# A change to a kernel

A Trainium2 kernel in Tile for eight cores. Each change is traced through the code before it is run; then its result is given, and at the end why.

## The inputs

From the reference program:

~~~python
D_MODEL = 1024
BATCH = 1
SEQ = 256
DEPTH = 2
N_EVEN = (DEPTH + 1) // 2
N_ODD = DEPTH // 2
EPS = 1e-6
CONV_W = 3
HG_HEADS = 4
HG_DK = 128
HG_DV = 128
HG_WIDTH = HG_HEADS * HG_DK
HG_CHUNK = 64
SC_WIDTH = D_MODEL - HG_WIDTH
SC_GROUPS = 8
AB_SIZES = (HG_WIDTH,) * 4 + (SC_WIDTH,) * 3
AB_IN = sum(AB_SIZES)
NSA_HEADS = 16
NSA_KV = 4
NSA_HPG = NSA_HEADS // NSA_KV
NSA_DH = D_MODEL // NSA_HEADS
CMP_LEN = 32
CMP_STRIDE = 16
CMP_HIDDEN = 256
SEL_BLOCK = 64
SEL_TOPN = 16
WINDOW = 512
NSA_QB = 64
NSA_SIZES = (NSA_HEADS * NSA_DH, 3 * NSA_HEADS) + (NSA_KV * NSA_DH,) * 6
NSA_IN = sum(NSA_SIZES)
REL_BUCKETS = 32
REL_MAX_DIST = 1024
D_FF = 2816
kernel_name = 'hybrid_hgrn2_shortconv_nsa_convffn_adaln'
_drawn_inputs = setup_float32
def setup_float32(seed: int = 0) -> dict:
    key = jax.random.key(0)
    keys = iter(jax.random.split(key, 40))
    def nrm(shape, scale):
        return jax.random.normal(next(keys), shape, jnp.float32) * scale
    D = D_MODEL
    return {
        'x': nrm((BATCH, SEQ, D), 1.0),
        'c': nrm((BATCH, D), 1.0),
        'mod_w': nrm((DEPTH, D, 6 * D), 0.5 * D ** -0.5),
        'mod_b': nrm((DEPTH, 6 * D), 0.02),
        'norm_mix_g': 1.0 + nrm((DEPTH, D), 0.02),
        'norm_ffn_g': 1.0 + nrm((DEPTH, D), 0.02),
        'ab_w_in': nrm((N_EVEN, D, AB_IN), D ** -0.5),
        'ab_w_out': nrm((N_EVEN, HG_WIDTH + SC_WIDTH, D), (HG_WIDTH + SC_WIDTH) ** -0.5),
        'hgrn_lb_logits': nrm((N_EVEN + 1, HG_WIDTH), 0.1),
        'hgrn_onorm_g': 1.0 + nrm((N_EVEN, HG_DV), 0.02),
        'sconv_w': nrm((N_EVEN, CONV_W, SC_WIDTH), CONV_W ** -0.5),
        'nsa_w_in': nrm((N_ODD, D, NSA_IN), D ** -0.5),
        'nsa_w_out': nrm((N_ODD, NSA_HEADS * NSA_DH, D), (NSA_HEADS * NSA_DH) ** -0.5),
        'nsa_cmp_pos_k': nrm((N_ODD, CMP_LEN, NSA_DH), 0.02),
        'nsa_cmp_pos_v': nrm((N_ODD, CMP_LEN, NSA_DH), 0.02),
        'nsa_cmp_w1_k': nrm((N_ODD, CMP_LEN * NSA_DH, CMP_HIDDEN), (CMP_LEN * NSA_DH) ** -0.5),
        'nsa_cmp_w2_k': nrm((N_ODD, CMP_HIDDEN, NSA_DH), CMP_HIDDEN ** -0.5),
        'nsa_cmp_w1_v': nrm((N_ODD, CMP_LEN * NSA_DH, CMP_HIDDEN), (CMP_LEN * NSA_DH) ** -0.5),
        'nsa_cmp_w2_v': nrm((N_ODD, CMP_HIDDEN, NSA_DH), CMP_HIDDEN ** -0.5),
        'rel_bias': nrm((REL_BUCKETS, NSA_HEADS), 0.5),
        'ffn_w_up': nrm((DEPTH, D, 2 * D_FF), D ** -0.5),
        'ffn_conv_w': nrm((DEPTH, CONV_W, D_FF), CONV_W ** -0.5),
        'ffn_w_down': nrm((DEPTH, D_FF, D), D_FF ** -0.5),
        'final_norm_g': 1.0 + nrm((D,), 0.02),
    }
def setup_float32(seed=0):
    import zlib
    import numpy as np
    out = dict(_drawn_inputs(seed))
    spreads = {}
    factors = {'norm_mix_g': 5.046,
     'norm_ffn_g': 28.279,
     'hgrn_lb_logits': 4.025,
     'hgrn_onorm_g': 64.0,
     'nsa_cmp_pos_k': 200.0,
     'nsa_cmp_pos_v': 200.0,
     'nsa_cmp_w1_k': 56.801,
     'nsa_cmp_w2_k': 58.605,
     'final_norm_g': 24.775,
     'nsa_cmp_w1_v': 14.307,
     'rel_bias': 64.0,
     'nsa_w_in': 3.348,
     'nsa_w_out': 3.095,
     'nsa_cmp_w2_v': 3.914}
    for name, (base, spread) in spreads.items():
        noise = np.random.default_rng([zlib.crc32(name.encode()), seed]).standard_normal(out[name].shape)
        drawn = base * np.exp(spread * noise) if base else spread * noise
        out[name] = jnp.asarray(drawn.astype(out[name].dtype))
    for name, factor in factors.items():
        out[name] = (out[name] * factor).astype(out[name].dtype)
    return out
def setup_inputs():
    return {k: jnp.asarray(v).astype(jnp.bfloat16) for k, v in setup_float32(0).items()}
~~~

## The kernel

This version passes the check below. Parts that the changes do not touch are left out, as marked.

~~~python
import contextlib
import math
import ml_dtypes
import numpy as np
import concourse.bass as bass
from concourse import mybir
F32 = mybir.dt.float32
BF = mybir.dt.bfloat16
A = mybir.ActivationFunctionType
OP = mybir.AluOpType
AX = mybir.AxisListType
GROUP = [list(range(8))]
ALL = ("core_a", "core_b", "hbm")
HEAD = ("core_a", "core_b")
NEG = -1.0e30
EPS = 1e-6
HG = 8
XH = 262
def input_shard_spec():
    return {
        "c": (None, ALL),
        "mod_w": (None, ALL, None),
# ... lines 23 to 31 left out
def rel_bucket(n):
    n = np.maximum(n, 0)
    big = 16 + (
        np.log(np.maximum(n, 16).astype(np.float32) / np.float32(16)).astype(np.float32)
        / np.float32(math.log(64.0)) * np.float32(16)
    ).astype(np.int32)
    return np.where(n < 16, n, np.minimum(big, 31))
def onehot(dist):
    out = np.zeros((33,) + dist.shape, np.float32)
    idx = np.where(dist >= 0, rel_bucket(dist), 32)
    np.put_along_axis(out, idx[None], 1.0, axis=0)
    return out
# ... lines 44 to 60 left out
def kernel(tc, ins, outs):
    with tc.manual_schedule():
        build(tc, ins, outs)
def build(tc, ins, outs):
# ... lines 65 to 76 left out
    ) as pp, tc.tile_pool(name="dr", bufs=1, space=bass.MemoryType.DRAM) as dr:
        def T(name, shape, dt=F32):
            return sb.tile(list(shape), dt, name=name)
        def TS(name, shape, dt, tag, nbytes):
            base = sb.tile([128, nbytes // 2], BF, name=name, tag=tag)
            n = int(np.prod(shape[1:]))
            ap = base[0 : shape[0], 0 : n * (2 if dt == F32 else 1)]
            if dt == F32:
                ap = ap.bitcast(F32)
            names = "abcd"[: len(shape) - 1]
            if len(names) > 1:
                ap = ap.rearrange(f"p ({' '.join(names)}) -> p {' '.join(names)}", **dict(zip(names, shape[1:])))
            return ap
        cnt = [0]
        def W(shape, dt=F32, tag=None):
            cnt[0] += 1
            return wk.tile(list(shape), dt, name=f"w{cnt[0]}", tag=tag or f"{dt}{shape}")
        def PS(dt=F32):
            cnt[0] += 1
            return pp.tile([128, 512] if dt == F32 else [128, 1024], dt, name=f"p{cnt[0]}", tag="ps")
        def gate(load, after):
            if after is not None:
                tc.add_manual_dep(
                    load.ins,
                    after.ins.name,
                    mybir.DependencyInfo(mybir.DependencyClass.Sync, mybir.DependencyReason.DATA),
                    reason="pace",
                )
            return load
# ... lines 106 to 119 left out
        def load_mod(l, part, after=None):
            o, n = ((0, 2048), (2048, 4096))[part]
            modw[l, part] = sb.tile([128, n], BF, name=f"modw{l}{part}", tag=f"modw{part}")
            for i in range(0, n, 2048):
                gate(
                    sy.dma_start(out=modw[l, part][:, i : i + 2048], in_=ins["mod_w"][l][:, o + i : o + i + 2048]), after
                )
# ... lines 127 to 133 left out
        AS = T("AS", [128, 8, 16])
# ... lines 135 to 138 left out
        def small_loads():
            sy.dma_start(
                out=rows2[0:12, :],
                in_=ins["mod_b"][:].rearrange("l (c n) -> (l c) n", n=1024)[:, bass.ds(spid * 128, 128)],
            )
            sy.dma_start(out=rows2[12:14, :], in_=ins["norm_mix_g"][:, bass.ds(spid * 128, 128)])
            sy.dma_start(out=rows2[17:19, :], in_=ins["hgrn_lb_logits"][:])
            sy.dma_start(out=rows2[20:23, :], in_=ins["sconv_w"][0])
            sy.dma_start(out=rows2[14:16, :], in_=ins["norm_ffn_g"][:])
            sy.dma_start(out=rows2[16:17, :], in_=ins["final_norm_g"][:].unsqueeze(0))
            sy.dma_start(out=pars[:], in_=par_d[bass.ds(spar, 1)].rearrange("a p c -> (a p) c"))
            sy.dma_start(out=ogb[:], in_=ins["hgrn_onorm_g"][:].to_broadcast([128, 128]))
# ... lines 151 to 157 left out
        def load_ab(i, after=None, ks=slice(0, 8)):
            gate(sy.dma_start(out=abw[:, i, ks], in_=aw[:, ks, bass.ds(i * 512 + shead * 128, 128)]), after)
# ... lines 160 to 164 left out
        abo = sb.tile([128, 2, 1024], BF, name="abo", tag="ow")
# ... lines 166 to 196 left out
        FT = [(0, 128), (128, 128), (256, 96)]
        def load_up(l, after=None, part=(0, 1)):
            if 0 in part:
                upw[l] = sb.tile([128, 2, 8, 352], BF, name=f"upw{l}", tag="upw")
            uw = ins["ffn_w_up"][l].rearrange("(k p) n -> p k n", p=128)
            for i in part:
                gate(sy.dma_start(out=upw[l][:, i], in_=uw[:, :, bass.ds(i * 2816 + spid * 352, 352)]), after)
        def load_down(l, after=None, part=(2, 0, 1)):
            if 2 in part:
                dnw[l] = sb.tile([128, 3, 1024], BF, name=f"dnw{l}", tag="dnw")
            for j in part:
                o, n = FT[j]
                gate(sy.dma_start(out=dnw[l][0:n, j], in_=ins["ffn_w_down"][l][o : o + n, :]), after)
# ... lines 210 to 214 left out
        U = [T(f"U{j}", [128, 64 >> j, 4]) for j in range(7)]
# ... lines 216 to 230 left out
        VB, VMG, VFG, VFIN, VLB, VON, VSC = 0, 12, 14, 16, 17, 19, 20
        mods = T("mods", [128, 12])
        def mod_mm(l, part):
            n = (2, 4)[part]
            p = PS()
            for S_ in range(8):
                for a_ in range(n):
                    o = 2 * (S_ * n + a_)
                    c_ = a_ * 1024 + S_ * 128
                    pe.matmul(p[:, o : o + 2], lhsT=modw[l, part][:, c_ : c_ + 128], rhs=chl[:], start=True, stop=True)
            return p
        def mod_red(l, part, p):
            n = (2, 4)[part]
            mp = T(f"mp{l}{part}", [128, 8, n])
            v.tensor_reduce(
                mp[:].rearrange("p s n -> p (s n)"), p[:, 0 : 16 * n].rearrange("p (i c) -> p i c", c=2), AX.X, OP.add
            )
            return mp
        def mod_send(l, part, p, blk, dst, mp=None):
            mp = mp or mod_red(l, part, p)
            cc = blk[0]
            inc = cc.remote_dma_broadcast_einops(dst[:], mp[:], remote_sem=cc.sems[0], rearrange="R p S f -> S p R f")
            return lambda: cc.wait_inc(cc.sems[0], inc, acquire=[dst[:]])
        def mod_sum(l, part, src):
            n = (2, 4)[part]
            i = 6 * l + 2 * part
            t = W([128, n], tag="modt")
            v.tensor_reduce(t[:], src[:].rearrange("p r n -> p n r"), AX.X, OP.add)
            v.tensor_tensor(mods[:, i : i + n], t[:], vec[:, VB + i : VB + i + n], OP.add)
        def scale_cols(dst, sci, gcol):
            v.scalar_tensor_tensor(dst, mods[:, sci : sci + 1], 1.0, vec[:, gcol : gcol + 1], OP.add, OP.mult)
        pw = PS()
        def warm_x(n):
            for i in range(n):
                pe.matmul(pw[:], lhsT=xt[:, 0, 0:128], rhs=xt[:, 0, 0:512], start=True, stop=True)
        pe.matmul(pw[0:1, 0:1], lhsT=mean[:], rhs=mean[:], start=True, stop=True)
        warm_x(5)
        ss = T("ss", [128, 3])
        rt = W([128, 2])
        dg = T("dg", [128, 2, 2, 128], BF)
        sq = W([128, 1024], BF, tag="sqx")
        def sumsq(sl, j, o, on_act):
            if on_act:
                sc.activation(sq[:, sl], xt[:, j, sl], A.Square, scale=1.0 / 32.0, accum_out=ss[:, o : o + 1])
            else:
                v.tensor_tensor_reduce(
                    sq[:, sl], xt[:, j, sl], xt[:, j, sl], 1.0 / 1024.0, EPS, OP.mult, OP.add, ss[:, o : o + 1]
                )
        def diag(j):
            js = slice(j, j + 1)
            gp.tensor_tensor(rt[:, js], ss[:, js], mhalf[:, js], OP.pow)
            v.tensor_scalar(dg[:, j, 0], identb, rt[:, js], None, OP.mult)
            v.scalar_tensor_tensor(dg[:, j, 1], identb, rt[:, js], dg[:, j, 0], OP.mult, OP.subtract)
        sumsq(slice(0, 512), 0, 0, False)
        sumsq(slice(512, 1024), 0, 2, True)
        v.tensor_tensor(ss[:, 0:1], ss[:, 0:1], ss[:, 2:3], OP.add)
        diag(0)
        v.tensor_copy(identf[:], identb)
# ... lines 289 to 298 left out
        v.tensor_reduce(
            as0[:].rearrange("p (a s) -> p s a", a=2), p[:, 0:32].rearrange("p (s a c) -> p s a c", a=2, c=2), AX.X, OP.add
        )
        last = v.tensor_tensor(as0[:], as0[:], b8[:], OP.add)
        inc = cas.remote_dma_broadcast_einops(AS[:], as0[:], remote_sem=cas.sems[0], repeat="R p f -> S p R f")
        loads0(last)
        sumsq(slice(0, 512), 1, 1, False)
        sumsq(slice(512, 1024), 1, 2, True)
        v.tensor_tensor(ss[:, 1:2], ss[:, 1:2], ss[:, 2:3], OP.add)
        diag(1)
        px = [PS() for _ in range(4)]
        def px_mm(k, j):
            for hl in range(2):
                pe.matmul(
                    px[k // 2][:, k % 2 * 256 + j * 128 : k % 2 * 256 + j * 128 + 128],
                    lhsT=xt[:, j, k * 128 : k * 128 + 128],
                    rhs=dg[:, j, hl],
                    start=hl == 0,
                    stop=hl == 1,
                )
# ... lines 319 to 321 left out
        gp.memset(warm_src[:], 1.0)
        cas.wait_inc(cas.sems[0], inc, acquire=[AS[:]])
        opened.close()
        shf = T("shf", [128, 16])
        v.tensor_reduce(shf[:], AS[:].rearrange("p r n -> p n r"), AX.X, OP.add)
        v.tensor_tensor(shf[:, 8:16], shf[:, 8:16], gcol[:], OP.mult)
        g0 = sb.tile([128, 8, 2 * XH], BF, name="g0", tag="gg")
        hi0 = g0[:, :, 2:258]
        lo0 = g0[:, :, 260:516]
        for hl in range(2):
            gp.memset(g0[:, :, 258 * hl : 258 * hl + 2], 0.0)
        def own(k, hl, a, b):
            return g0[:, k, bass.ds(epar * 128 + (258 * hl + a), b - a)]
        for k in range(8):
            xf = sb.tile([128, 256], F32, name=f"xf{k}", tag=f"xf{k % 4}")
            sc.activation(
                xf[:], px[k // 2][:, k % 2 * 256 : k % 2 * 256 + 256], A.Identity, scale=shf[:, 8 + k : 9 + k], bias=shf[:, k : k + 1]
            )
            v.tensor_copy(hi0[:, k], xf[:])
            (gp if k in (1, 3, 5) else v).tensor_tensor(lo0[:, k], xf[:], hi0[:, k], OP.subtract)
        def block(outs, sems, stream):
            stack = contextlib.ExitStack()
            cc = stack.enter_context(tc.collective(replica_groups=GROUP, shared_outs=outs, sems=sems, stream=stream))
            return cc, stack
        def send_pair(name, g, mk, x, a, sh, warms, blk, s0, middle=None):
            cc, stack = blk
            nx = g.shape[3]
            nh = (nx - 2) // 130
            warm(warms[0])
            sends = []
            for hh in range(2):
                mk(hh)
                if hh == 0:
                    for h_ in range(2):
                        send = sb.tile([128, XH], BF, name=f"{name}s{h_}", tag=f"gs{h_}")[:, 0:nx]
                        sv = send[:, 0 : nx - 2].rearrange("p (h n) -> p h n", h=nh)
                        gp.memset(sv[:, :, 129:130], 0.0)
                        gp.tensor_copy(sv[:, 0, 128:129], sh)
                        if nh == 2:
                            gp.tensor_tensor(sv[:, 1, 128:129], sh, sv[:, 0, 128:129], OP.subtract)
                        sends.append((send, sv))
                send, sv = sends[hh]
                xh = x[:, hh * 128 : hh * 128 + 128]
                sq = W([128, 128], tag="sq")
                sc.mul(sv[:, 0, 0:128], xh, a)
                v.tensor_tensor(sq[:], xh, xh, OP.mult)
                p = PS()
                pe.matmul(p[:, 0:1], lhsT=sq[:], rhs=mean[:], start=True, stop=True)
                if nh == 2:
                    v.scalar_tensor_tensor(sv[:, 1, 0:128], xh, a, sv[:, 0, 0:128], OP.mult, OP.subtract)
                v.tensor_scalar(send[:, nx - 2 : nx].bitcast(F32), p[:, 0:1], EPS / 8, None, OP.add)
                inc = cc.remote_dma_broadcast_einops(
                    g[:, hh].bitcast(F32), send.bitcast(F32), remote_sem=cc.sems[s0 + hh], repeat="R p f -> S p R f"
                )
                if middle and hh == 0:
                    middle()
                warm(warms[1 + hh])
            sent = gp.memset(probe[:], 0.0)
            for hh in range(2):
                cc.wait_inc(cc.sems[s0 + hh], inc, acquire=[g[:, hh]])
            stack.close()
            return sent
        def rstd_half(g, hh, rt):
            ms = W([128, 1], tag="ms")
            v.tensor_reduce(ms[:], g[:, hh, :, g.shape[3] - 2 : g.shape[3]].bitcast(F32).rearrange("p r j -> p j r"), AX.X, OP.add)
            gp.tensor_tensor(rt[:, hh : hh + 1], ms[:], mhalf[:, 0:1], OP.pow)
        def rstd_rows(rt, hh, dst):
            p2 = PS()
            pe.matmul(
                p2[:, 0:128], lhsT=rt[:, hh : hh + 1].to_broadcast([128, 128]), rhs=identf[:], start=True, stop=True
            )
            sc.copy(dst, p2[:, 0:128])
        def xr(g, hh, k, hl, a, b):
            return g[:, hh, k, hl * 130 + a : hl * 130 + b]
        def proj(p, wfn, rfn, hls, at=None):
            n = 8 * hls
            i = 0
            for hl in range(hls):
                for k in range(8):
                    if at and i == at[0]:
                        at[1]()
                    pe.matmul(p, lhsT=wfn(k), rhs=rfn(k, hl), start=i == 0, stop=i == n - 1)
                    i += 1
        def proj_tok(p, wfn, lfn, hls):
            n = 8 * hls
            i = 0
            for hl in range(hls):
                for k in range(8):
                    pe.matmul(p, lhsT=lfn(k, hl), rhs=wfn(k), start=i == 0, stop=i == n - 1)
                    i += 1
        yr = TS("yr", [128, 8, 128], F32, "rcv0", 4096)
        gf0 = sb.tile([128, 2, 8, XH], BF, name="gf0", tag="gf")
        m0r = T("m0r", [128, 8, 4])
        blk = block([m0r[:], yr, gf0[:]], 4, "x")
        def a2a(r_, produce, blk, between=None):
            cc, _ = blk
            send = produce()
            inc = cc.remote_dma_broadcast_einops(r_, send, remote_sem=cc.sems[1], rearrange="R p S f -> S p R f")
            if between:
                between()
            cc.wait_inc(cc.sems[1], inc, acquire=[r_])
        probe = T("probe", [128, 1], BF)
        def warm(n):
            p = PS()
            for i in range(n):
                pe.matmul(p[:], lhsT=identb, rhs=warm_src[:], start=True, stop=True)
# ... lines 428 to 470 left out
        def fill(n):
            for o, l_, r_, i in fillers[:n]:
                pe.matmul(o, lhsT=l_, rhs=r_, start=i == 0, stop=i == 15)
            del fillers[:n]
# ... lines 475 to 478 left out
        )
        att = TS("att", [128, 3, 8, 128], F32, "att", 12288)
        KL, QL = att[:, 0], att[:, 1]
        sc.activation(KL[:, 0], z[:, 128:256], A.Identity, scale=lbc[:, 2:3], bias=lbc[:, 1:2])
# ... lines 483 to 497 left out
        def level(j, k_, q_):
            lvp[j] = PS()
            pe.matmul(lvp[j][:, 0:128], lhsT=k_, rhs=q_, start=True, stop=True)
        def merge(j):
            v.copy_predicated(am[:], lvm[:, j].bitcast(mybir.dt.uint16), lvp.pop(j)[:, 0:128])
# ... lines 503 to 513 left out
            def blocks(ap):
                return ap.rearrange("p (b two h) -> p b two h", two=2, h=h)
# ... lines 516 to 538 left out
        at = T("at", [128, 128])
# ... lines 540 to 549 left out
        sq = W([128, 128], tag="sq128")
        ms = W([128, 1], tag="oms")
        sc.activation(sq[:], po[:, 0:128], A.Square, accum_out=ms[:])
        u = W([128, 130], tag="u130")
        v.tensor_tensor(u[:], psv[:, 0:130], gcs[:], OP.mult)
        v.tensor_scalar(ms[:], ms[:], 1.0 / 128.0, EPS, OP.mult, OP.add)
        ort = W([128, 1], tag="ort")
        gp.tensor_tensor(ort[:], ms[:], mhalf[:, 0:1], OP.pow)
        v.tensor_scalar(u[:, 0:2], u[:, 0:2], parf, None, OP.mult)
        y = W([128, 128], tag="y")
        v.tensor_scalar(y[:], u[:, 0:128], vec[:, VSC : VSC + 1], None, OP.mult)
        sg = T("sg", [128, 128])
        sc.activation(sg[:], pg[:, 0:128], A.Silu)
        tap = lambda j: v.scalar_tensor_tensor(
            y[:], u[:, j : j + 128], vec[:, VSC + j : VSC + j + 1], y[:], OP.mult, OP.add
        )
# ... lines 566 to 578 left out
        v.tensor_tensor(ohl[:, 0, 1], pt[:, 0:128], ohl[:, 0, 0], OP.subtract)
        m0wait = mod_send(0, 1, pm0, blk, m0r)
        x0 = T("x0", [128, 256])
        cw = T("cw", [128, 3, 6])
        ws = T("ws", [128, 3, 2])
        fa = T("fa", [128, 2])
        bc = T("bc", [128, 4, 15])
        posT = T("posT", [128, 32], BF)
        bias_row = T("bias_row", [128, 4, 384], BF)
        bias = T("bias", [128, 4, 256], BF)
        skew = dr.tile([128 * 1536], BF, name="skew")
        def side1():
            for h in range(4):
                p = PS()
                pe.matmul(p[:, 0:384], lhsT=rb[:, h : h + 1].to_broadcast([33, 128]), rhs=ohs[:], start=True, stop=True)
                sc.copy(bias_row[:, h], p[:, 0:384])
            pp_ = PS(BF)
            pe.transpose(pp_[:, 0:32], prow[:], identb[0:32, 0:32])
            sc.copy(posT[:], pp_[:, 0:32])
            pbc = PS()
            for n in range(15):
                pe.matmul(pbc[:, n * 4 : n * 4 + 4], lhsT=ohcs[:, n], rhs=rb[:], start=True, stop=True)
            sc.copy(bc[:], pbc[:, 0:60].rearrange("p (n h) -> p h n", h=4))
        def mods0():
# ... lines 603 to 612 left out
            v.tensor_reduce(
                ws[:].rearrange("p j l -> p (j l)"), cw[:].rearrange("p j (l w) -> p (j l) w", w=3), AX.X, OP.add
            )
            m0wait()
            mod_sum(0, 1, m0r)
            scale_cols(fa[:, 0:1], 4, VFG)
            side1()
        def out0():
            nonlocal last
            ys = TS("ys", [128, 8, 128], F32, "snd0", 4096)
            pys = [PS() for _ in range(4)]
            for i, (kk, hl) in enumerate(((1, 0), (1, 1), (0, 0), (0, 1))):
                for S_ in range(8):
                    pe.matmul(
                        pys[S_ // 2][:, S_ % 2 * 128 : S_ % 2 * 128 + 128],
                        lhsT=abo[:, kk, S_ * 128 : S_ * 128 + 128],
                        rhs=ohl[:, kk, hl],
                        start=i == 0 and S_ % 2 == 0,
                        stop=i == 3 and S_ % 2 == 1,
                    )
            for i in range(4):
                dst = ys[:, 2 * i : 2 * i + 2].rearrange("p a b -> p (a b)")
                last = (v.tensor_copy if i % 2 else sc.copy)(dst, pys[i][:, 0:256])
            return ys
        a2a(yr, out0, blk, mods0)
        x1 = T("x1", [128, 256])
        def mixed(y, gcol, xin, xout):
            def mk(hh):
                hs = slice(hh * 128, hh * 128 + 128)
                t = W([128, 128], tag="ysum")
                v.tensor_reduce(t[:], y.rearrange("p (h a) t -> p a t h", a=2)[:, hh], AX.X, OP.add)
                v.scalar_tensor_tensor(xout[:, hs], t[:], mods[:, gcol : gcol + 1], xin[:, hs], OP.mult, OP.add)
            return mk
        def ffn(l, mk, x, name, hls, sdt, warms, blk, g, gnext, more=(), pace=None, mid=None, between=None, side=None):
            rt = T(name + "rt", [128, 2])
            sent = send_pair(name, g, mk, x, fa[:, l : l + 1], mods[:, 6 * l + 3 : 6 * l + 4], warms, blk, 2)
            if pace:
                pace(sent)
            g2 = mods[:, 6 * l + 5 : 6 * l + 6]
            h = sb.tile([128, 3, 2, 256], BF, name=name + "h", tag="ffnh")
            gt = sb.tile([128, 3, 258], F32, name=name + "gt", tag="ffngt")
            bb = T(name + "bb", [128, 3, 2])
            rbc = sb.tile([128, 256], F32, name=name + "rb", tag="rbcf")
            pt = {}
            def up(hh, j):
                o, n = FT[j]
                pt[j] = (PS(), PS())
                for a_, p in enumerate(pt[j]):
                    w_ = 128 if hh else 129
                    proj(
                        p[0:n, 0:w_],
                        lambda k: upw[l][:, a_, k, o : o + n],
                        lambda k, hl: xr(g, hh, k, hl, 0, w_),
                        hls,
                        (6 - 6 * hh if hls == 1 else 0, lambda: rstd_rows(rt, hh, rbc[:, hh * 128 : hh * 128 + 128]))
                        if j == 0 and a_
                        else None,
                    )
            st = {}
            def e1(hh, j):
                o, n = FT[j]
                pgt, pup = pt.pop(j)
                hs = slice(hh * 128, hh * 128 + 128)
                gj = gt[0:n, j, hh * 128 : hh * 128 + 130]
                u = sb.tile([128, 128], F32, name=f"{name}u{hh}{j}", tag=f"ffu{j}")
                v.tensor_tensor(gj[:, 2:130], pgt[0:n, 0:128], rbc[0:n, hs], OP.mult)
                if hls == 2:
                    v.tensor_tensor(u[0:n], pup[0:n, 0:128], rbc[0:n, hs], OP.mult)
                if hh == 0:
                    sc.mul(gj[:, 0:2], pgt[0:n, 128:129].to_broadcast([n, 2]), -1.0)
                c = sb.tile([128, 128], F32, name=f"{name}c{hh}{j}", tag=f"ffc{j}")
                wc = lambda w_: cw[0:n, j, 3 * l + w_ : 3 * l + w_ + 1]
                sc.mul(c[0:n], gj[:, 0:128], wc(0))
                if hh == 0:
                    sc.copy(bb[0:n, j, 1:2], pup[0:n, 128:129])
                    gp.tensor_scalar(bb[0:n, j, 0:1], gj[:, 0:1], ws[0:n, j, l : l + 1], -1.0, OP.mult, OP.mult)
                if hls == 1:
                    sc.copy(u[0:n], pup[0:n, 0:128])
                    gp.tensor_tensor(u[0:n], u[0:n], rbc[0:n, hs], OP.mult)
                st[hh, j] = (n, hs, gj, c, wc, u)
            def e2(hh, j):
                n, hs, gj, c, wc, u = st[hh, j]
                for w_ in (1, 2):
                    v.scalar_tensor_tensor(c[0:n], gj[:, w_ : w_ + 128], wc(w_), c[0:n], OP.mult, OP.add)
                sc.activation(c[0:n], c[0:n], A.Silu, bias=bb[0:n, j, 0:1])
            def e3(hh, j):
                n, hs, gj, c, wc, u = st.pop((hh, j))
                if hls == 2:
                    hf = W([128, 128], tag="ffh")
                    v.scalar_tensor_tensor(hf[0:n], u[0:n], bb[0:n, j, 1:2], c[0:n], OP.add, OP.mult)
                    sc.copy(h[0:n, j, 0, hs], hf[0:n])
                    gp.tensor_tensor(h[0:n, j, 1, hs], hf[0:n], h[0:n, j, 0, hs], OP.subtract)
                else:
                    v.scalar_tensor_tensor(h[0:n, j, 0, hs], u[0:n], bb[0:n, j, 1:2], c[0:n], OP.add, OP.mult)
            def down(hh):
                hs = slice(hh * 128, hh * 128 + 128)
                pd = [PS() for _ in range(4)]
                for j, (o, n) in enumerate(FT):
                    for S_ in range(8):
                        for hl in range(hls):
                            pe.matmul(
                                pd[S_ // 2][:, S_ % 2 * 128 : S_ % 2 * 128 + 128],
                                lhsT=dnw[l][0:n, j, S_ * 128 : S_ * 128 + 128],
                                rhs=h[0:n, j, hl, hs],
                                start=j == 0 and hl == 0 and S_ % 2 == 0,
                                stop=j == 2 and hl == hls - 1 and S_ % 2 == 1,
                            )
                ysd = TS(f"{name}y{hh}", [128, 8, 128], sdt, f"snd{hh}", 4096)
                for i in range(4):
                    dst = ysd[:, 2 * i : 2 * i + 2].rearrange("p a b -> p (a b)")
                    last = (v.tensor_copy if i % 2 and hls == 1 else sc.copy)(dst, pd[i][:, 0:256])
                return ysd, last
            seq = [(hh, j) for hh in range(2) for j in range(3)]
            rcv = [TS(f"{name}r{hh}", [128, 8, 128], sdt, f"rcv{hh}", 4096) for hh in range(2)]
            rstd_half(g, 0, rt)
            more = list(more)
            cc, stack = blk = block(rcv + [gnext] + more, 4 + len(more), "y")
            def ship(hh):
                y, last = down(hh)
                inc = cc.remote_dma_broadcast_einops(
                    rcv[hh], y, remote_sem=cc.sems[len(more) + hh], rearrange="R p S f -> S p R f"
                )
                return inc, last
            for i in range(8):
                if i < 6:
                    up(*seq[i])
                if hls == 1 and i < 6:
                    e1(*seq[i])
                if 0 <= i - 1 < 6:
                    e2(*seq[i - 1])
                if 0 <= i - 2 < 6:
                    e3(*seq[i - 2])
                if hls == 2 and i < 6:
                    e1(*seq[i])
                if i == 0:
                    rstd_half(g, 1, rt)
                if side:
                    side(i, blk)
            ship(0)
            if mid:
                mid()
            inc, last = ship(1)
            if between:
                between(last)
            for hh in range(2):
                cc.wait_inc(cc.sems[len(more) + hh], inc, acquire=[rcv[hh]])
            xn = T(name + "x", [128, 256])
            sums = {}
            def mkn(hh):
                hs = slice(hh * 128, hh * 128 + 128)
                if sdt == BF:
                    if hh == 0:
                        for h_ in range(2):
                            sums[h_] = PS()
                            for r in range(8):
                                pe.matmul(
                                    sums[h_][:, 0:128], lhsT=identb, rhs=rcv[h_][:, r], start=r == 0, stop=r == 7
                                )
                    t = sums[hh]
                else:
                    t = W([128, 128], tag="ysum")
                    v.tensor_reduce(t[:], rcv[hh].rearrange("p r t -> p t r"), AX.X, OP.add)
                v.scalar_tensor_tensor(xn[:, hs], t[:, 0:128], g2, x[:, hs], OP.mult, OP.add)
            return xn, mkn, (cc, stack)
        nw = ins["nsa_w_in"][0].rearrange("(k p) n -> p k n", p=128)
        kw6 = T("kw6", [128, 8, 6, 64], BF)
# ... lines 779 to 782 left out
        def load_cmp(i):
            nm = "kv"[i]
            sy.dma_start(out=w1[i], in_=ins["nsa_cmp_w1_" + nm][0].rearrange("(m p) n -> p m n", p=128))
            sy.dma_start(out=w2[i][:], in_=ins["nsa_cmp_w2_" + nm][0].rearrange("(m p) n -> p m n", p=128))
        def loads1(after):
            load_down(0, after, (0, 1))
            load_mod(1, 0)
            for i in (0, 2, 4, 1, 3, 5):
                sy.dma_start(out=kw6[:, :, i], in_=nw[:, :, bass.ds(1072 + i * 256 + shead * 64, 64)])
            w1b = TS("w1", [128, 2, 16, 256], BF, "big", 16384)
            w1.extend(w1b[:, i] for i in range(2))
            sy.dma_start(out=skew[:].rearrange("(p f) -> p f", p=128), in_=bias_row[:].rearrange("p h f -> p (h f)"))
            load_mod(1, 1)
            load_cmp(0)
        kdup = TS("kdup", [128, 4, 8, 128], BF, "att", 12288)
        vv = T("vv", [128, 2, 2, 192], BF)
        vcm = T("vcm", [15, 192], BF)
        m6r = T("m6r", [128, 8, 2])
        m6wait = []
        swp = T("swp", [128, 128], BF)
        def dup(step, blk):
            if step == 5:
                m6wait.append(mod_send(1, 0, mod_mm(1, 0), blk, m6r))
            if step == 0:
                gp.memset(vv[:], 0.0)
                gp.memset(vcm[:], 0.0)
                for i in range(2):
                    gp.tensor_copy(swp[:, 64 * i : 64 * i + 64], identb[:, 64 - 64 * i : 128 - 64 * i])
            if 1 <= step <= 3:
                i = step - 1
                for a_ in range(2):
                    gp.tensor_copy(kdup[:, i, :, 64 * a_ : 64 * a_ + 64], kw6[:, :, i if i < 2 else 2 + 2 * a_])
        posb = T("posb", [128, 2, 2])
        w2d = T("w2d", [128, 2, 2, 64], BF)
        a1 = T("a1", [128, 1])
        def cmp_bias(i, p=None):
            p = PS()[:] if p is None else p
            for hh in range(2):
                for m in range(16):
                    pe.matmul(
                        p[:, hh : hh + 1],
                        lhsT=w1[i][:, m, hh * 128 : hh * 128 + 128],
                        rhs=posT[:, 16 * i + m : 16 * i + m + 1],
                        start=m == 0,
                        stop=m == 15,
                    )
            sc.mul(posb[:, i], p[:, 0:2], 0.5)
        def mid1():
            for a_ in range(2):
                gp.tensor_copy(w2d[:, :, a_], w2[0][:])
            m6wait[0]()
            mod_sum(1, 0, m6r)
            scale_cols(a1[:], 7, VMG + 1)
        def between1(last):
            cmp_bias(0)
        g1 = sb.tile([128, 2, 8, XH], BF, name="g1", tag="gg")
        x2, mk2, blk = ffn(
            0, mixed(yr, 2, x0, x1), x1, "f0", 2, F32, (6, 6, 1), blk, gf0, g1[:], [m6r[:]], loads1, mid1, between1, dup
        )
        now = sb.tile([128, 2, 1024], BF, name="now", tag="ow")
# ... lines 843 to 857 left out
        def middle1():
            nonlocal pmod
            warm(4)
            pmod = mod_mm(1, 1)
        pmod = None
        sent = send_pair("g1", g1, mk2, x2, a1[:], mods[:, 6:7], (3, 5, 0), blk, 3, middle1)
        mp8 = mod_red(1, 1, pmod)
        loads2(sent)
        sc.activation(junk[:], mean[:], A.Exp)
        hid = T("hid", [128, 2, 2, 2, 15], BF)
        kcs = T("kcs", [128, 2, 2, 272], BF)
        rbc1 = sb.tile([128, 256], F32, name="rbc1", tag="rbcg")
        ks = T("ks", [128, 256], BF)
        kbs = {}
        def proj_half(p, i, hh, hls):
            w_ = 128 if hh else 129
            proj(
                p[:, hh * 129 : hh * 129 + w_], lambda k: kdup[:, i, k], lambda k, hl: xr(g1, hh, k, hl, 0, w_), hls
            )
        def kc_post(p, i, hh, pool=False, low=True):
# ... lines 878 to 894 left out
        def kc_low(hh, t):
            for a_ in range(2):
                sl = slice(64 * a_, 64 * a_ + 64)
                ds_ = slice(1 - a_ + hh * 128, 129 - a_ + hh * 128)
                v.scalar_tensor_tensor(
                    kcs[sl, 0, 1, ds_], t[sl], kbs[0][sl], kcs[sl, 0, 0, ds_], OP.add, OP.subtract
                )
# ... lines 902 to 928 left out
        def hidden2(i, zz, th):
            hf = W([128, 2, 15], tag="zhf")
            v.scalar_tensor_tensor(hf[:], th[:], 1.0, zz[:], OP.add, OP.mult)
            v.tensor_copy(hid[:, i, :, 0], hf[:])
            if i == 0:
                v.tensor_tensor(hid[:, i, :, 1], hf[:], hid[:, i, :, 0], OP.subtract)
# ... lines 935 to 943 left out
        proj_tok(pvr(0), vw, lambda k, hl: xr(g1, 0, k, hl, 0, 128), 1)
        proj_tok(pvr(2), vw, lambda k, hl: xr(g1, 0, k, hl, 128, 129).to_broadcast([128, 128]), 1)
        kc_post(pk[0], 0, 0)
        rstd_half(g1, 1, rt1)
        m1 = sb.tile([128, 8, 2, 132], BF, name="m1", tag="my")
        for hl in range(2):
# ... lines 950 to 966 left out
        for i in range(2):
            p = PS()
            proj(p[:, 0:129], lambda k: qw[:, k, i * 128 : i * 128 + 128], lambda k, hl: m1[:, k, hl, 2:131], 2)
            b8 = W([128, 1], tag="b8")
            t = W([128, 128], tag="qt")
# ... lines 972 to 983 left out
        pgt = PS()
        proj_tok(pgt[:, 0:48], lambda k: gw[:, k], lambda k, hl: m1[:, k, hl, 2:130], 1)
        proj_tok(pgt[:, 48:96], lambda k: gw[:, k], lambda k, hl: xr(g1, 0, k, hl, 128, 129).to_broadcast([128, 128]), 1)
        psw = PS()
        pe.matmul(psw[:, 0:256], lhsT=swp[:], rhs=qh[:].rearrange("p a b -> p (a b)"), start=True, stop=True)
# ... lines 989 to 995 left out
        def att_scores(a_):
            for b in range(2):
                pscore[b, a_] = PS()
                pe.matmul(pscore[b, a_][:], lhsT=identb, rhs=bias[:, a_:4:2], start=True, stop=False)
            for b in (a_, 1 - a_):
                bs = slice(64 * b, 64 * b + 64)
                for i in range(2):
                    pe.matmul(
                        pscore[b, a_][:, i * 256 : i * 256 + 256],
                        lhsT=(qh if a_ == b else qsw)[bs, i],
                        rhs=ks[bs],
                        start=False,
                        stop=i == 1,
                    )
        def att_max(b, a_):
            v.tensor_reduce(
                nms[:, a_, b], pscore[b, a_][:].rearrange("p (h k) -> p h k", h=2), AX.X, OP.max, negate=True
            )
        def att_exp(b, a_):
            p = pscore.pop((b, a_))
            pb = sb.tile([128, 2, 256], BF, name=f"pb{b}{a_}", tag=f"pb{b}{a_}")
            for i in range(2):
                sc.activation(
                    pb[:, i],
                    p[:, i * 256 : i * 256 + 256],
                    A.Exp,
                    bias=nms[:, a_, b, i : i + 1],
                    accum_out=dens[:, a_, b, i : i + 1],
                )
            pbs[b, a_] = pb
        def att_scale(a_, bs=(0, 1)):
            if 0 in bs:
                v.reciprocal(dens[:, a_], dens[:, a_])
                v.tensor_tensor(dens[:, a_], dens[:, a_], gates[:, 1:3, a_], OP.mult)
            for b in bs:
                for i in range(2):
                    if b and i:
                        gp.tensor_scalar(pbs[b, a_][:, i], pbs[b, a_][:, i], dens[:, a_, b, i : i + 1], None, OP.mult)
                    elif b and a_:
                        sc.mul(pbs[b, a_][:, i], pbs[b, a_][:, i], dens[:, a_, b, i : i + 1])
                    else:
                        v.tensor_scalar(pbs[b, a_][:, i], pbs[b, a_][:, i], dens[:, a_, b, i : i + 1], None, OP.mult)
        pos_ = {}
        def att_tr(b, a_):
            pb = pbs.pop((b, a_))
            pt = PS(BF)
            for i in range(2):
                for j in range(2):
                    s_ = (2 * i + j) * 128
                    pe.transpose(pt[:, s_ : s_ + 128], pb[:, i, j * 128 : j * 128 + 128], identb)
            return pt
        def att_evac(b, a_, pt, on_act):
            pbT = sb.tile([128, 4, 128], BF, name=f"pbT{b}{a_}", tag=f"pbT{b}{a_}")
            (sc.copy if on_act else v.tensor_copy)(pbT[:].rearrange("p a b -> p (a b)"), pt[:, 0:512])
            return pbT
        def att_pv(b, a_, pbT):
            if a_ not in pos_:
                pos_[a_] = PS()
            for i in range(2):
                for j in range(2):
                    pe.matmul(
                        pos_[a_][:, 0:128],
                        lhsT=vv[:, j, b, 64 - 64 * i : 192 - 64 * i],
                        rhs=pbT[:, 2 * i + j],
                        start=b == 0 and i + j == 0,
                        stop=False,
                    )
        gates = T("gates", [128, 3, 2, 2])
        yr1 = TS("yr1", [128, 8, 128], BF, "rcv0", 4096)
        gf1 = TS("gf1", [128, 2, 8, 132], BF, "gf", 32 * XH)
        m8r = T("m8r", [128, 8, 4])
        kcm = T("kcm", [128, 15])
        att_scores(0)
        v.scalar_tensor_tensor(gb48[:], pgt[:, 0:48], r21[:, 1:2], gb48[:], OP.mult, OP.add)
        att_max(0, 0)
        sc.activation(gb48[:], gb48[:], A.Tanh, scale=0.5)
        for i, (t, b8) in enumerate(qts):
            sc.activation(qf[:, i], t[:], A.Identity, bias=b8[:])
        pzk = w1_mm(0)
        att_exp(0, 0)
        att_max(1, 0)
        zk = hidden(0, pzk)
        v.scalar_tensor_tensor(
            vv[:, 0, :, 64:128],
            pvv[:, 0:128].rearrange("p (b d) -> p b d", b=2),
            rt1[:, 0:1],
            vb[:].rearrange("p (b d) -> p b d", b=2),
            OP.mult,
            OP.add,
        )
        att_scores(1)
        blk = block([m8r[:], yr1, gf1], 4, "x")
        v.tensor_scalar(
            gates[:],
            gb48[:].rearrange("p (b h) -> p b h", b=3)[:, :, bass.ds(vhead * 4, 4)].rearrange("p b (i a) -> p b a i", a=2),
            0.5,
            0.5,
            OP.mult,
            OP.add,
        )
        gates_op = gp.tensor_scalar(gates[:, 0], gates[:, 0], pval, None, OP.mult)
        load_up(1, gates_op)
        load_down(1)
        att_exp(1, 0)
        hidden2(0, *zk)
        proj_half(pk[1], 1, 1, 1)
        att_max(0, 1)
        pkc = PS()[:, 0:15]
        for hl in range(2):
            for hh in range(2):
                pe.matmul(
                    pkc, lhsT=w2d[:, hh].rearrange("p a d -> p (a d)"), rhs=hid[:, 0, hh, hl],
                    start=hl + hh == 0, stop=hl + hh == 2,
                )
        att_exp(0, 1)
        proj_tok(pvr(1), vw, lambda k, hl: m1[:, k, hl, 2:130], 1)
        v.tensor_copy(kcm[:], pkc)
        kc_post(pk[1], 1, 1, True)
# ... lines 1114 to 1127 left out
        cmp_bias(1, pgt[:, 96:98])
        warm(1)
        att_scale(0)
        pT00 = att_tr(0, 0)
# ... lines 1132 to 1136 left out
        mx = W([128, 4], tag="mx")
        v.tensor_reduce(mx[:], scs[:], AX.X, OP.max)
        v.tensor_tensor(scs[:], scs[:], mx[:].unsqueeze(2).to_broadcast([128, 4, 15]), OP.subtract)
        pc = W([128, 4, 15], BF, tag="pc")
# ... lines 1141 to 1145 left out
        dc = W([128, 4], tag="dc")
        v.tensor_reduce(dc[:], pc[:], AX.X, OP.add)
        v.reciprocal(dc[:], dc[:])
        v.tensor_tensor(
# ... lines 1150 to 1160 left out
        for hh in range(2):
            pe.matmul(pvc[0:15, 0:64], lhsT=hid[:, 1, hh, 0], rhs=w2[1][:, hh], start=hh == 0, stop=hh == 1)
        pcT = T("pcT", [15, 4, 128], BF)
        m8wait = mod_send(1, 1, None, blk, m8r, mp8)
        pT01 = att_evac(0, 1, pT01, True)
        pT11 = att_evac(1, 1, pT11, True)
# ... lines 1167 to 1170 left out
        def att_cmp(a_):
            for i in range(2):
                pe.matmul(
                    pos_[a_][:, 0:128],
                    lhsT=vcm[:, 64 - 64 * i : 192 - 64 * i],
                    rhs=pcT[:, a_ + 2 * i],
                    start=False,
                    stop=i == 1,
                )
            (v.tensor_copy if a_ else sc.copy)(oT[:, a_], pos_[a_][:, 0:128])
        def out1():
            ys1 = TS("ys1", [128, 8, 128], BF, "snd0", 4096)
            att_pv(1, 0, pT10)
            att_pv(0, 1, pT01)
# ... lines 1185 to 1188 left out
            for a_ in range(2):
                for S_ in range(8):
                    pe.matmul(
                        py[S_ // 2][:, S_ % 2 * 128 : S_ % 2 * 128 + 128],
                        lhsT=now[:, a_, S_ * 128 : S_ * 128 + 128],
                        rhs=oT[:, a_],
                        start=a_ == 0 and S_ % 2 == 0,
                        stop=a_ == 1 and S_ % 2 == 1,
                    )
            for i in range(4):
                dst = ys1[:, 2 * i : 2 * i + 2].rearrange("p a b -> p (a b)")
                (v.tensor_copy if i % 2 else sc.copy)(dst, py[i][:, 0:256])
            sc.activation(junk[:], mean[:], A.Silu)
            return ys1
        def idle1():
            warm(2)
            mod_sum(1, 1, m8r)
            scale_cols(fa[:, 1:2], 10, VFG + 1)
        a2a(yr1, out1, blk, idle1)
        x3 = T("x3", [128, 256])
        fg = TS("fg", [128, 2, 8, 132], BF, "gf2", 4224)
        x4, mk4, (cc, stack) = ffn(1, mixed(yr1, 8, x2, x3), x3, "f1", 1, BF, (8, 5, 1), blk, gf1, fg)
        fo = TS("fo", [128, 2, 8, 128], BF, "att", 12288)
        fs = [sb.tile([128, 132], BF, name=f"fs{hh}", tag=f"gs{hh}") for hh in range(2)]
        xg = [W([128, 128], tag="xa") for hh in range(2)]
        for hh in range(2):
            gp.memset(fs[hh][:, 130:132], 0.0)
        def scaled(hh):
            mk4(hh)
            v.tensor_scalar(xg[hh][:], x4[:, hh * 128 : hh * 128 + 128], vec[:, VFIN : VFIN + 1], None, OP.mult)
        scaled(0)
        for hh in range(2):
            sq = W([128, 128], tag="sq")
            sc.activation(sq[:], x4[:, hh * 128 : hh * 128 + 128], A.Square)
            p = PS()
            pe.transpose(p[:, 0:128], xg[hh][:], identf[:])
            p2 = PS()
            pe.matmul(p2[:, 0:1], lhsT=sq[:], rhs=mean[:], start=True, stop=True)
            sc.copy(fs[hh][:, 0:128], p[:, 0:128])
            if hh == 0:
                scaled(1)
            v.tensor_scalar(fs[hh][:, 128:130].bitcast(F32), p2[:, 0:1], EPS / 8, None, OP.add)
            inc = cc.remote_dma_broadcast_einops(
                fg[:, hh].bitcast(F32), fs[hh][:].bitcast(F32), remote_sem=cc.sems[2 + hh], repeat="R p f -> S p R f"
            )
        for hh in range(2):
            cc.wait_inc(cc.sems[2 + hh], inc, acquire=[fg[:, hh]])
        stack.close()
        frt = T("frt", [128, 2])
        for hh in range(2):
            ms = W([128, 1], tag="ms")
            v.tensor_reduce(ms[:], fg[:, hh, :, 128:130].bitcast(F32).rearrange("p r j -> p j r"), AX.X, OP.add)
            gp.tensor_tensor(frt[:, hh : hh + 1], ms[:], mhalf[:, 0:1], OP.pow)
        for hh in range(2):
            v.tensor_scalar(fo[:, hh, 0:6], fg[:, hh, 0:6, 0:128], frt[:, hh : hh + 1], None, OP.mult)
            sc.mul(fo[:, hh, 6:8], fg[:, hh, 6:8, 0:128], frt[:, hh : hh + 1])
            (sc if hh else sy).dma_start(
                out=out[0][hh * 128 : hh * 128 + 128, :].rearrange("p (r n) -> p r n", r=8), in_=fo[:, hh]
            )
~~~

## The check

Each version is built for the chip and then run in the instruction-level simulator with its race detector on. The run must end, and the outputs must be finite and agree with the reference within bounds. A version can fail by a data race, a semaphore race, a deadlock, NaN or inf, wrong values, a read of memory that it has not written, or a refusal by the build. The simulator fills memory that was never written with NaN and refuses most reads of bytes that still belong to an earlier tile. Tile gives a tile its slot at its first write; tiles of one tag take their slots in the order in which the code first writes them, while other ready work may be reordered; a deadlock over slots is found when the kernel is built.

## Change 1, to the kernel above

~~~diff
--- before.py
+++ after.py
@@ -343,10 +343,11 @@
             stack = contextlib.ExitStack()
             cc = stack.enter_context(tc.collective(replica_groups=GROUP, shared_outs=outs, sems=sems, stream=stream))
             return cc, stack
-        def send_pair(name, g, mk, x, a, sh, warms, blk, s0, middle=None):
+        def send_pair(name, g, mk, x, a, sh, warms, blk, s0, middle=None, st=None):
             cc, stack = blk
             nx = g.shape[3]
-            nh = (nx - 2) // 130
+            nh = nx // 130
+            ss = T(f"{name}ss", [128, 2]) if st is not None else None
             warm(warms[0])
             sends = []
             for hh in range(2):
@@ -354,7 +355,7 @@
                 if hh == 0:
                     for h_ in range(2):
                         send = sb.tile([128, XH], BF, name=f"{name}s{h_}", tag=f"gs{h_}")[:, 0:nx]
-                        sv = send[:, 0 : nx - 2].rearrange("p (h n) -> p h n", h=nh)
+                        sv = send[:, 0 : 130 * nh].rearrange("p (h n) -> p h n", h=nh)
                         gp.memset(sv[:, :, 129:130], 0.0)
                         gp.tensor_copy(sv[:, 0, 128:129], sh)
                         if nh == 2:
@@ -364,26 +365,39 @@
                 xh = x[:, hh * 128 : hh * 128 + 128]
                 sq = W([128, 128], tag="sq")
                 sc.mul(sv[:, 0, 0:128], xh, a)
+                def ship():
+                    return cc.remote_dma_broadcast_einops(
+                        g[:, hh].bitcast(F32), send.bitcast(F32), remote_sem=cc.sems[s0 + hh], repeat="R p f -> S p R f"
+                    )
+                if st is not None:
+                    inc = ship()
                 v.tensor_tensor(sq[:], xh, xh, OP.mult)
                 p = PS()
                 pe.matmul(p[:, 0:1], lhsT=sq[:], rhs=mean[:], start=True, stop=True)
                 if nh == 2:
                     v.scalar_tensor_tensor(sv[:, 1, 0:128], xh, a, sv[:, 0, 0:128], OP.mult, OP.subtract)
-                v.tensor_scalar(send[:, nx - 2 : nx].bitcast(F32), p[:, 0:1], EPS / 8, None, OP.add)
-                inc = cc.remote_dma_broadcast_einops(
-                    g[:, hh].bitcast(F32), send.bitcast(F32), remote_sem=cc.sems[s0 + hh], repeat="R p f -> S p R f"
-                )
+                stat = send[:, nx - 2 : nx].bitcast(F32) if st is None else ss[:, hh : hh + 1]
+                v.tensor_scalar(stat, p[:, 0:1], EPS / 8, None, OP.add)
+                if st is None:
+                    inc = ship()
+                else:
+                    cc.remote_dma_broadcast_einops(
+                        st[:, hh], stat, remote_sem=cc.sems[s0 + 2 + hh], repeat="R p f -> S p R f"
+                    )
                 if middle and hh == 0:
                     middle()
                 warm(warms[1 + hh])
             sent = gp.memset(probe[:], 0.0)
             for hh in range(2):
                 cc.wait_inc(cc.sems[s0 + hh], inc, acquire=[g[:, hh]])
+                if st is not None:
+                    cc.wait_inc(cc.sems[s0 + 2 + hh], inc, acquire=[st[:, hh]])
             stack.close()
             return sent
-        def rstd_half(g, hh, rt):
+        def rstd_half(g, hh, rt, st=None):
             ms = W([128, 1], tag="ms")
-            v.tensor_reduce(ms[:], g[:, hh, :, g.shape[3] - 2 : g.shape[3]].bitcast(F32).rearrange("p r j -> p j r"), AX.X, OP.add)
+            stat = g[:, hh, :, g.shape[3] - 2 : g.shape[3]].bitcast(F32) if st is None else st[:, hh]
+            v.tensor_reduce(ms[:], stat.rearrange("p r j -> p j r"), AX.X, OP.add)
             gp.tensor_tensor(rt[:, hh : hh + 1], ms[:], mhalf[:, 0:1], OP.pow)
         def rstd_rows(rt, hh, dst):
             p2 = PS()
@@ -643,9 +657,9 @@
                 v.tensor_reduce(t[:], y.rearrange("p (h a) t -> p a t h", a=2)[:, hh], AX.X, OP.add)
                 v.scalar_tensor_tensor(xout[:, hs], t[:], mods[:, gcol : gcol + 1], xin[:, hs], OP.mult, OP.add)
             return mk
-        def ffn(l, mk, x, name, hls, sdt, warms, blk, g, gnext, more=(), pace=None, mid=None, between=None, side=None):
+        def ffn(l, mk, x, name, hls, sdt, warms, blk, g, gnext, more=(), pace=None, mid=None, between=None, side=None, stg=None):
             rt = T(name + "rt", [128, 2])
-            sent = send_pair(name, g, mk, x, fa[:, l : l + 1], mods[:, 6 * l + 3 : 6 * l + 4], warms, blk, 2)
+            sent = send_pair(name, g, mk, x, fa[:, l : l + 1], mods[:, 6 * l + 3 : 6 * l + 4], warms, blk, 2, None, stg)
             if pace:
                 pace(sent)
             g2 = mods[:, 6 * l + 5 : 6 * l + 6]
@@ -724,7 +738,7 @@
                 return ysd, last
             seq = [(hh, j) for hh in range(2) for j in range(3)]
             rcv = [TS(f"{name}r{hh}", [128, 8, 128], sdt, f"rcv{hh}", 4096) for hh in range(2)]
-            rstd_half(g, 0, rt)
+            rstd_half(g, 0, rt, stg)
             more = list(more)
             cc, stack = blk = block(rcv + [gnext] + more, 4 + len(more), "y")
             def ship(hh):
@@ -745,7 +759,7 @@
                 if hls == 2 and i < 6:
                     e1(*seq[i])
                 if i == 0:
-                    rstd_half(g, 1, rt)
+                    rstd_half(g, 1, rt, stg)
                 if side:
                     side(i, blk)
             ship(0)
@@ -1062,8 +1076,9 @@
                     )
         gates = T("gates", [128, 3, 2, 2])
         yr1 = TS("yr1", [128, 8, 128], BF, "rcv0", 4096)
-        gf1 = TS("gf1", [128, 2, 8, 132], BF, "gf", 32 * XH)
+        gf1 = TS("gf1", [128, 2, 8, 130], BF, "gf", 32 * XH)
         m8r = T("m8r", [128, 8, 4])
+        gs1 = T("gstat1", [128, 2, 8, 1])
         kcm = T("kcm", [128, 15])
         att_scores(0)
         v.scalar_tensor_tensor(gb48[:], pgt[:, 0:48], r21[:, 1:2], gb48[:], OP.mult, OP.add)
@@ -1084,7 +1099,7 @@
             OP.add,
         )
         att_scores(1)
-        blk = block([m8r[:], yr1, gf1], 4, "x")
+        blk = block([m8r[:], yr1, gf1, gs1[:]], 6, "x")
         v.tensor_scalar(
             gates[:],
             gb48[:].rearrange("p (b h) -> p b h", b=3)[:, :, bass.ds(vhead * 4, 4)].rearrange("p b (i a) -> p b a i", a=2),
@@ -1207,7 +1222,7 @@
         a2a(yr1, out1, blk, idle1)
         x3 = T("x3", [128, 256])
         fg = TS("fg", [128, 2, 8, 132], BF, "gf2", 4224)
-        x4, mk4, (cc, stack) = ffn(1, mixed(yr1, 8, x2, x3), x3, "f1", 1, BF, (8, 5, 1), blk, gf1, fg)
+        x4, mk4, (cc, stack) = ffn(1, mixed(yr1, 8, x2, x3), x3, "f1", 1, BF, (8, 5, 1), blk, gf1, fg, between=lambda last: warm(4), stg=gs1)
         fo = TS("fo", [128, 2, 8, 128], BF, "att", 12288)
         fs = [sb.tile([128, 132], BF, name=f"fs{hh}", tag=f"gs{hh}") for hh in range(2)]
         xg = [W([128, 128], tag="xa") for hh in range(2)]
~~~

### Trace

1. The diff, hunk by hunk.
   - `send_pair` gains `st=None`. `nh` becomes `nx // 130`. A tile `ss` `[128, 2]` F32 named `{name}ss` exists only when `st` is given.
   - `sv` is cut as `0 : 130 * nh` instead of `0 : nx - 2`.
   - `ship()` is a local closure. With `st` it runs right after `sc.mul`. The statistic then goes to `ss[:, hh]` and is sent on its own to `st[:, hh]`, on `sems[s0 + 2 + hh]`. Extra waits acquire `st[:, hh]`.
   - `rstd_half` can read `st[:, hh]` instead of the tail of `g`.
   - `ffn` gains `stg` and hands it to `send_pair` and to both `rstd_half` calls.
   - `gf1` shrinks from 132 to 130 columns. `gs1` is a new F32 tile `[128, 2, 8, 1]`.
   - The x block grows to four shared outputs and 6 semaphores.
   - The f1 call passes `stg=gs1` and `between=lambda last: warm(4)`.

2. Do the callers without `st` keep their layout? `gf0` and `g1` have `nx = XH = 262`. Old `nh` is 260 // 130 = 2 and new `nh` is 262 // 130 = 2. `sv` is `send[:, 0:260]` both ways, and `stat` is `send[:, 260:262].bitcast(F32)`, written before `inc = ship()`. The order of operations is as before for both callers.

3. The f1 caller has `gf1` with `nx = 130`, so `nh = 1` and `sv = send[:, 0:130]` viewed `p 1 130`. Bytes by writer: columns 0:128 by `sc.mul(sv[:, 0, 0:128], xh, a)`, column 128 by `gp.tensor_copy(sv[:, 0, 128:129], sh)`, column 129 by `gp.memset(sv[:, :, 129:130], 0.0)`. All 130 columns sent have a writer earlier in program order, for both buffers, since the two-buffer setup runs at hh = 0. Nothing unwritten leaves in the broadcast.

4. Does anything write `send` after the early ship? The only later writer is the `nh == 2` low-part line, which does not run at `nh = 1`. The statistic now goes to `ss`. At hh = 1, `send` is the other buffer, tag `gs1`. The later `fs` tiles take tags `gs0` and `gs1`, with reuse tracked by Tile. Reordering the send therefore exposes no half-written buffer.

5. Does the closure bind the right values? `ship` reads `hh`, `send`, `g`, `cc` and `s0` when it is called, and each call is in the same trip that defines it: hh = 0 gives `gf1[:, 0]` and `sems[2]`, hh = 1 gives `gf1[:, 1]` and `sems[3]`. `ffn`'s own `ship(hh)` is in another scope. `ss` inside `send_pair` is a local that hides the early `ss`, which that function does not use. `st = {}` in `ffn` does not collide, because the new argument there is `stg`.

6. Shapes. `gf1` needs 2·8·130 = 2080 BF16 elements, and the base has 32·262 / 2 = 4192. `g[:, hh].bitcast(F32)` is `[128, 8, 65]`; the half offset is 1040 elements and the rank stride 130, both even, so the 4-byte view is aligned. `send.bitcast(F32)` is `[128, 65]`. The statistic goes from `[128, 1]` F32 to `gs1[:, hh]` `[128, 8, 1]`, which fits `R p f -> S p R f` with f = 1. Four bytes per partition is a small transfer; the Trainium skill gives that a bandwidth cost and states no minimum size for a copy.

7. Semaphores of the x block, now six. `mod_send` uses `sems[0]` with m8r, `a2a` uses `sems[1]`, the data broadcasts use `sems[2]` and `sems[3]`, and the statistics use `sems[4]` and `sems[5]`. With `s0 = 2`, `s0 + 2 + hh` reaches 5, inside six. The positional call `blk, 2, None, stg` lands on `s0, middle, st`. No semaphore has two kinds of sender, so an early data arrival cannot meet a statistic wait.

8. Is `inc` right for the statistic waits? The value returned by the statistic broadcast is dropped, and the waits use the data broadcast's `inc`. That is safe if the count goes by senders and completions and not by bytes. The skill page on DMA says a semaphore counts engines up to a full 16 whatever the bytes, and both transfers have 128 partitions as the slowest dimension and the same eight ranks. Both `send_pair` and `ffn` already use one `inc` for two semaphores. The helper's inside is not printed, so a small residue remains, but no line makes the two counts differ.

9. The reader of the statistic. `rstd_half(g, 0, rt, stg)` reads `st[:, 0]` as `p j r` = `[128, 1, 8]` and reduces to `ms` `[128, 1]`, the shape the tail view gave. `cc.wait_inc(cc.sems[s0 + 2 + hh], ..., acquire=[st[:, hh]])` precedes it for both halves, before `stack.close()`. All eight words of each half are written by the eight ranks. `EPS / 8` is still added per rank, so the sum has one EPS. Does any reader still use the last two columns of `gf1`? `xr` with `hls = 1` reads 0:129 of 130, and no other printed line reads them.

10. Memory of the new names. `gs1` holds 64 bytes per partition and `f1ss` 8, each under its own name. `gs1[:]` is in the block's shared outputs, so remote writes fall under the same entry handshake as m8r. `ss[:, 0:1]` is being read by its broadcast while `ss[:, 1:2]` is written: different bytes. VectorE reads `p` in PSUM and writes F32 to SBUF, which is legal.

11. `warm(4)` in `between`. It runs after `ship(1)`, whose `down` filled four `PS` tiles emptied by copies. The warm tile takes one "ps" slot behind them and has no waiting reader in the printed lines. It needs only older tiles to be evacuated, and the evacuations in `down` do not depend on it, so no slot cycle forms. Its operands are `identb` and `warm_src`. `identb` is read again by `mkn` afterwards. The allocation of `warm_src` is left out; no printed tile names a tag known to replace it. `lambda last` matches `between(last)`.

12. Order across cores. Each core issues data 0, statistic 0, data 1, statistic 1 and only then waits. No send depends on a wait for a peer's send of the same block, and the block closes after all four waits, so no circular wait appears.

13. Weighing. No certain fault was found. The riskiest new access is the read of `gs1` in `rstd_half`, closed by the `acquire=[st[:, hh]]` wait on its own semaphore. The remaining doubts are the borrowed `inc` and the unseen builder limits for six semaphores and a 4-byte row. The forecast is that this version passes.

Verdict before the run: it passes the check (chance of passing: 82 in 100).

### Result

The version passed the check.

## Why change 1 passed

A near version deadlocked:

~~~text
concourse.bass_interp.DeadlockException: Deadlock detected!
Tile f1s1_1950 (needed by I-1951, InstMemset from kernel.py::359) is waiting for a slot of tag 'gs1' of pool 'sb' (bufs=1); all of that tag's slots are held by gs1_1605.
If the tiles on a line above must be live at the same time, raise bufs= for their tag or give some of them another tag.
Core 0, ins I-1952, InstTensorCopy from kernel.py::360 deadlocked waiting for instruction I-1951, InstMemset from kernel.py::359 to start in instruction I-1952
Core 0, ins I-1955, InstRemoteDMABroadcastHostgenTriggerAnt from kernel.py::369 deadlocked waiting for instruction I-1952, InstTensorCopy from kernel.py::360 to start in instruction I-1955
[cut]
~~~

From that version to this one:

~~~diff
--- before.py
+++ after.py
@@ -1079,5 +1079,5 @@
         gf1 = TS("gf1", [128, 2, 8, 130], BF, "gf", 32 * XH)
         m8r = T("m8r", [128, 8, 4])
-        gs1 = T("gs1", [128, 2, 8, 1])
+        gs1 = T("gstat1", [128, 2, 8, 1])
         kcm = T("kcm", [128, 15])
         att_scores(0)
~~~

The easiest place to break was the name of the new statistics tile. In pool "sb" a tile made by `T(name, ...)` carries no explicit tag, and the message shows `gs1_1605` holding tag 'gs1', so there the name served as the tag. `send_pair` already uses that tag for its second send buffer: `tag=f"gs{h_}"` with h_ = 1.

In the near version `gs1 = T("gs1", [128, 2, 8, 1])` took the only slot (bufs=1). The message says `f1s1_1950`, the f1 send buffer, waits for that slot at its memset, with all slots held by `gs1_1605`. The statistics tile cannot release it: `rstd_half(g, 0, rt, stg)` and `rstd_half(g, 1, rt, stg)` read it after the statistic broadcasts, which follow that memset in program order. That is a cycle, found before any chip is reached.

`T("gstat1", ...)` gives the tile its own tag, so `gs0` and `gs1` serve only send buffers and the later `fs` tiles, which follow each other in time.

The rest holds from the code. All 130 columns of `sv` are written before the early `ship()`. The statistics have `sems[4]` and `sems[5]`, and `acquire=[st[:, hh]]` holds the reduce. The borrowed `inc` is right because each push adds 2 per sender, 16 in all, whatever the bytes.

The trace in hindsight. Step 10 touched the deciding point, "each under its own name", but did not compare that name with the literal tags `gs0` and `gs1`, which step 4 had listed; the slot cycle was never tested. Steps 3, 7 and 9 close the written bytes, the semaphores and the reader.

False: step 12, "only then waits" and "the block closes after all four waits". `wait_inc` executes nothing by default; later accesses to the acquired buffers wait. Also false there: "No send depends on a wait for a peer's send of the same block". The data sends scale `x3`, which `mixed(yr1, 8, x2, x3)` computes from `yr1`, and the peers fill `yr1` in the same block through `a2a(yr1, out1, blk, idle1)`. No circle forms, because the sends of that exchange need nothing from `gf1` or the statistics tile.

The doubt over `inc` in step 8 is settled by the count of 16 that the eight senders make on each semaphore; six semaphores and the 4-byte row were accepted by the build and the simulator. Step 11 rested on the left-out allocation of `warm_src`.

To carry over. When a change adds a tile to a bufs=1 pool whose untagged tiles are tagged by name, compare the new name with every literal and formatted tag in that pool, such as `f"gs{h_}"`, and ask whether both tiles must be live together.
